# A change to a kernel

A Trainium2 kernel in Tile for eight cores. Each change is traced through the code before it is run; then its result is given, and at the end why.

## The inputs

From the reference program:

~~~python
D_MODEL = 1024
BATCH = 1
SEQ = 512
DEPTH = 1
GRID_W = 64
CTX_LEN = 256
EPS = 1e-6
N_MOD = 6
MLA_V = 128
MLA_HEADS = D_MODEL // MLA_V
MLA_NOPE = 128
MLA_ROPE = 64
MLA_QK = MLA_NOPE + MLA_ROPE
MLA_Q_RANK = 3 * D_MODEL // 4
MLA_KV_RANK = D_MODEL // 4
MLA_WIDTH = MLA_HEADS * MLA_V
ROPE_BASE = 10000.0
Q_BLOCK = 128
HG_DK = 128
HG_HEADS = D_MODEL // HG_DK
HG_DV = D_MODEL // HG_HEADS
HG_FDIM = HG_HEADS * HG_DK
HG_WIDTH = HG_HEADS * HG_DV
HG_CHUNK = 64
N_EXPERTS = 32
TOP_K = 4
D_EXPERT = D_MODEL
SWIGLU_LIMIT = 7.0
SWIGLU_ALPHA = 1.702
MOE_BLOCK = 128
IN_SPLITS = (MLA_Q_RANK, MLA_KV_RANK + MLA_ROPE, HG_FDIM, HG_FDIM, HG_FDIM, HG_WIDTH, HG_WIDTH, D_MODEL, D_MODEL)
D_IN = MLA_Q_RANK + MLA_KV_RANK + MLA_ROPE + 3 * HG_FDIM + 2 * HG_WIDTH + 2 * D_MODEL
kernel_name = 'hybrid_mla_hgrn2_moe_diffusion_block'
~~~

## The kernel

This version passes the check below. Parts that the changes do not touch are left out, as marked.

~~~python
import numpy as np
import concourse.bass as bass
from concourse import mybir
F32 = mybir.dt.float32
F16 = mybir.dt.float16
BF = mybir.dt.bfloat16
AF = mybir.ActivationFunctionType
ALU = mybir.AluOpType
AX = mybir.AxisListType
GROUPS = [list(range(8))]
EPS = 1e-6
NB = 2
NA = 8 // NB
CAP = 104
LN_EXP = "natural_log_exp_and_others"
def input_shard_spec():
    e = ("core_a", "core_b", "hbm")
    return {
        "x": (None, e, None),
        "ctx": (None, e, None),
        "c": (None, e),
        "c_ctx": (e,),
# ... lines 23 to 30 left out
def _consts():
    inv = 10000.0 ** (-np.arange(16, dtype=np.float64) / 16)
    t = np.arange(512)
    ang = np.concatenate([(t // 64)[:, None] * inv, (t % 64)[:, None] * inv], -1)
    cos, sin = np.cos(ang), np.sin(ang)
    qtab = np.concatenate([cos, cos, -sin, sin], -1).T.astype(np.float32)
    own = np.zeros((8, 96, 128), np.float32)
    for r in range(8):
        own[r, :64, :32] = cos[r * 64 : r * 64 + 64]
        own[r, :64, 32:64] = cos[r * 64 : r * 64 + 64]
        own[r, :64, 64:96] = -sin[r * 64 : r * 64 + 64]
        own[r, :64, 96:] = sin[r * 64 : r * 64 + 64]
        own[r, 64:, :64] = 1.0
    mask = np.zeros((2, 6, 32, 32), np.float32)
    for li, m in enumerate([16, 8, 4, 2, 1]):
        for s in range(32):
            for u in range(32):
                if s // (2 * m) == u // (2 * m):
                    if s % (2 * m) < m <= u % (2 * m):
                        mask[0, li, s, u] = 1
                    if u % (2 * m) < m <= s % (2 * m):
                        mask[1, li, s, u] = 1
    mask[:, 5] = np.eye(32)
    mask = np.tile(mask.transpose(2, 0, 1, 3), (4, 1, 1, 1)).reshape(128, 2 * 6 * 32)
    misc = np.zeros((128, 384), np.float32)
    misc[:, 0:128] = np.eye(128)
    misc[:, 128:256] = np.triu(np.ones((128, 128)), 1)
    misc[:, 256:384] = np.arange(1, 129)[None, :]
    s = np.arange(128)[:, None]
    t = np.arange(128)[None, :]
    dec = np.zeros((16, 128, 128), np.float32)
    dec[0] = s > t
    dec[1] = s <= t
    dec[2] = s >= t
    dec[3] = s < t
    for i, m in enumerate([64, 32, 16, 8, 4, 2]):
        b = t // (2 * m) * (2 * m)
        left = t - b < m
        dec[4 + 2 * i] = np.where(left, (s > t) & (s < b + m), (s >= b + m) & (s <= t))
        dec[5 + 2 * i] = np.where(left, (s >= t) & (s < b + m), (s >= b + m) & (s < t))
    dec = dec.transpose(1, 0, 2).reshape(128, 16 * 128)
    return [a.astype(np.float16) for a in (qtab, mask, misc, dec)] + [own.reshape(768, 128)]
def kernel(tc, ins, outs):
    nc = tc.nc
    pid = nc.partition_id()
    names = ("qtab", "mask", "misc", "dec", "own")
    consts = {n: nc.inline_tensor(a, name="c_" + n) for n, a in zip(names, _consts())}
    with nc.allow_non_contiguous_dma(reason="small strided loads"):
        _body(tc, nc, ins, outs[0], pid, consts)
def _body(tc, nc, ins, out, pid, consts):
    pe, ve, sc, gp, sy = nc.tensor, nc.vector, nc.scalar, nc.gpsimd, nc.sync
    P = tc.alloc_tile_pool(name="persist", bufs=1, side="left")
    X0 = tc.alloc_tile_pool(name="early", bufs=1, side="left")
    MA = tc.alloc_tile_pool(name="mixa", bufs=1, side="left")
    MB = tc.alloc_tile_pool(name="mixb", bufs=1, side="right")
    PS = tc.alloc_tile_pool(name="ps", bufs=2, space=bass.MemoryType.PSUM)
    def ps(tag="ps", bufs=2, dt=F32):
        return PS.tile([128, 512 if dt == F32 else 1024], dt, tag=tag, bufs=bufs, name=tag)
    def psD():
        return ps("pD", 2)
    def psA(dt=F32):
        return ps("pA", 3, dt)
    def bc(ap, shape):
        return ap.broadcast_to(shape)
    sync_dep = mybir.DependencyInfo(mybir.DependencyClass.Sync, mybir.DependencyReason.DATA)
    def gate(dma, after):
        tc.add_manual_dep(dma.ins, after.ins.name, sync_dep, reason="load order")
    stage_c = P.tile([128, 2], BF, name="stage_c")
    sc.dma_start(out=stage_c[:, 0:1], in_=ins["c"].rearrange("o p -> p o"))
    sc.dma_start(out=stage_c[:, 1:2], in_=ins["c_ctx"].rearrange("(p o) -> p o", o=1))
    x_own = X0.tile([96, 1024], BF, name="x_own")
    sy.dma_start(out=x_own[0:64, :], in_=ins["x"][0, :, :])
    sy.dma_start(out=x_own[64:96, :], in_=ins["ctx"][0, :, :])
    wmA = X0.tile([128, 2048], BF, name="wmA")
    sy.dma_start(out=wmA[:], in_=ins["w_mod"][0, :, 0:2048])
    misc = P.tile([128, 384], F16, name="misc")
    sc.dma_start(out=misc[:], in_=consts["misc"][:, :])
    ident, ltri, iota1 = misc[:, 0:128], misc[:, 128:256], misc[:, 256:384]
    gv = P.tile([128, 36], BF, name="gv")
    sc.dma_start(out=gv[:, 0:8], in_=ins["norm_mix_g"].rearrange("o (p k) -> p (o k)", k=8))
    bmod = P.tile([128, 6, 8], BF, name="bmod")
    sc.dma_start(out=bmod[:], in_=ins["b_mod"].rearrange("o (i p k) -> p (o i) k", i=6, k=8))
    gp.dma_start(out=gv[:, 32:36], in_=ins["hg_lb_logits"].rearrange("a b p -> p (a b)"))
    own_tab = P.tile([96, 128], F32, name="own_tab")
    gp.dma_start(out=own_tab[:], in_=consts["own"][bass.ds(pid * 96, 96), :])
    gp.dma_start(out=gv[:, 24:30], in_=ins["mla_q_norm_g"].rearrange("o (p k) -> p (o k)", k=6))
    gp.dma_start(out=gv[:, 30:32], in_=ins["mla_kv_norm_g"].rearrange("o (p k) -> p (o k)", k=2))
    gmix, gffn, gfin, gq, gkv = gv[:, 0:8], gv[:, 8:16], gv[:, 16:24], gv[:, 24:30], gv[:, 30:32]
    winv = ins["w_in"][0].rearrange("(p k) c -> p k c", k=8)
    wqkv = MA.tile([128, 8, 1088], BF, name="wqkv")
    wqkv_loads = [sy.dma_start(out=wqkv[:, 2 * h : 2 * h + 2, :], in_=winv[:, 2 * h : 2 * h + 2, 0:1088]) for h in range(4)]
    wh = MA.tile([128, 8, 7, 128], BF, name="wh")
    def load_wh(i):
        return sy.dma_start(out=wh[:, :, i, :], in_=winv[:, :, bass.ds(pid * 128 + (1088 + i * 1024), 128)])
    wh_loads = [load_wh(i) for i in (1, 2, 0)]
    dec = MB.tile([128, 16, 128], F16, name="dec")
    sy.dma_start(out=dec[:], in_=consts["dec"][:, :].rearrange("p (i c) -> p i c", i=16))
    wh_late = [load_wh(i) for i in (3, 4, 5, 6)]
    masks = MB.tile([128, 2, 6, 32], F16, name="masks")
    sy.dma_start(out=masks[:], in_=consts["mask"][:, :].rearrange("p (d l c) -> p d l c", d=2, l=6))
    hgg = MB.tile([128, 128], BF, name="hgg")
    sy.dma_start(out=hgg[:], in_=ins["hg_norm_g"][:, :].broadcast_to([128, 128]))
    wq = MB.tile([128, 6, 256], BF, name="wq")
    wqv = ins["w_q_b"][0].rearrange("(p k) c -> p k c", k=6)
    sy.dma_start(out=wq[:, :, 0:192], in_=wqv)
    sy.dma_start(out=wq[:, :, 192:224], in_=wqv[:, :, 160:192])
    sy.dma_start(out=wq[:, :, 224:256], in_=wqv[:, :, 128:160])
    wkv = MB.tile([128, 2, 256], BF, name="wkv")
    sy.dma_start(out=wkv[:], in_=ins["w_kv_b"][0].rearrange("(p k) c -> p k c", k=2))
    qtab = MB.tile([128, 512], F16, name="qtab")
    sy.dma_start(out=qtab[:], in_=consts["qtab"][:, :])
    wmB = X0.tile([128, 4096], BF, name="wmB")
    sy.dma_start(out=wmB[:], in_=ins["w_mod"][0, :, 2048:6144])
    sy.dma_start(out=gv[:, 8:16], in_=ins["norm_ffn_g"].rearrange("o (p k) -> p (o k)", k=8))
    sy.dma_start(out=gv[:, 16:24], in_=ins["final_norm_g"].rearrange("(p k) -> p k", k=8))
    w_rt = P.tile([128, 8, 32], BF, name="w_rt")
    sy.dma_start(out=w_rt[:], in_=ins["w_router"][0].rearrange("(p k) c -> p k c", k=8))
    b_rt = P.tile([1, 32], BF, name="b_rt")
    sy.dma_start(out=b_rt[:], in_=ins["b_router"][:, :])
    b_dn = P.tile([32, 1024], BF, name="b_dn")
    sy.dma_start(out=b_dn[:], in_=ins["b_down"].rearrange("o e c -> (o e) c"))
    b_gu = P.tile([128, 4, NA, 2 * NB], BF, name="b_gu")
    for e in range(4):
        sy.dma_start(out=b_gu[:, e], in_=ins["b_gate_up"][0, e].rearrange("(a p x) -> p a x", p=128, x=2 * NB))
    def load_gu(pool, e, tag, after=None):
        wgu = pool.tile([128, 8, 2048], BF, tag=tag, name=f"wgu{e}")
        for h in range(4):
            d = sy.dma_start(out=wgu[:, 2 * h : 2 * h + 2, :], in_=ins["w_gate_up"][0, e].rearrange("(p k) c -> p k c", k=8)[:, 2 * h : 2 * h + 2, :])
            if after is not None:
                gate(d, after)
        return wgu
    def load_dn(pool, e, tag, after=None):
        wdn = pool.tile([128, NA, NB, 1024], BF, tag=tag, name=f"wdn{e}")
        for h in range(2):
            d = sy.dma_start(out=wdn[:, 2 * h : 2 * h + 2], in_=ins["w_down"][0, e].rearrange("(a p b) c -> p a b c", p=128, b=NB)[:, 2 * h : 2 * h + 2])
            if after is not None:
                gate(d, after)
        return wdn
    sc.preload_act_table_set(LN_EXP)
    ones16 = P.tile([128, 128], F16, name="ones16")
    gp.memset(ones16[:], 1.0)
    onesbf = P.tile([128, 128], BF, name="onesbf")
    gp.memset(onesbf[:], 1.0)
    zrow = P.tile([1, 512], F16, name="zrow")
    gp.memset(zrow[:], 0.0)
    epsT = P.tile([128, 1], F32, name="epsT")
    ve.memset(epsT[:], EPS)
    identb = P.tile([128, 128], BF, name="identb")
    ve.tensor_copy(identb[:], ident)
    def sigmoid_of(dst, x, tmp):
        sc.activation(tmp, x, AF.Exp, scale=-1.0)
        sc.activation(tmp, tmp, AF.Ln, bias=1.0)
        sc.activation(dst, tmp, AF.Exp, scale=-1.0)
    def rsqrt_of(dst, ssq, n, tmp):
        sc.activation(tmp, ssq, AF.Ln, bias=epsT[0 : ssq.shape[0], :], scale=1.0 / n)
        return sc.activation(dst, tmp, AF.Exp, scale=-0.5)
    craw = P.tile([128, 2], F32, name="craw")
    ve.tensor_scalar(craw[:], stage_c[:], -40.0, None, ALU.max)
    csig = P.tile([128, 2], F32, name="csig")
    sigmoid_of(csig[:], craw[:], csig[:])
    cs = P.tile([128, 2], F16, name="cs")
# ... lines 192 to 194 left out
    for i in range(2):
        for k in range(8):
            pe.matmul(pm[:, (i * 8 + k) * 2 : (i * 8 + k) * 2 + 2], wAv[:, i, k, :], cs[:], start=True, stop=True)
    mA = P.tile([128, 32], F32, name="mA")
    mA_i = ve.tensor_copy(mA[:], pm[:, 0:32])
    for d in wqkv_loads[2:]:
        gate(d, mA_i)
    gA = P.tile([128, 8, 32], F32, name="gA")
    allgather(tc, gA, mA, "R p f -> S p R f")
    ssx = P.tile([96, 2], F32, name="ssx")
    lnx = P.tile([96, 1], F32, name="lnx")
    rsx = P.tile([96, 1], F32, name="rsx")
    junk = X0.tile([96, 1024], F16, name="junk")
    sc.activation(junk[:, 0:512], x_own[:, 0:512], AF.Square, accum_out=ssx[:, 0:1])
    ve.scalar_tensor_tensor(junk[:, 512:1024], x_own[:, 512:1024], 1.0, x_own[:, 512:1024], ALU.mult, ALU.mult, accum_out=ssx[:, 1:2])
    ve.tensor_tensor(ssx[:, 0:1], ssx[:, 0:1], ssx[:, 1:2], ALU.add)
    rsqrt_of(rsx[:], ssx[:, 0:1], 1024.0, lnx[:])
    xn = X0.tile([96, 1024], F16, name="xn")
    ve.tensor_scalar(xn[:], x_own[:], rsx[:], None, ALU.mult)
    pxn = psA(F16)
    xnv = xn[:].rearrange("t (p k) -> t k p", k=8)
    for k in range(8):
        pe.transpose(pxn[:, k * 96 : (k + 1) * 96], xnv[:, k, :], ident[0:96, 0:96])
    mods = P.tile([128, 2, 8, 2], F32, name="mods")
    ve.tensor_reduce(mods[:].rearrange("p i k v -> p (i k v)"), gA[:].rearrange("p r f -> p f r"), AX.X, ALU.add)
    ve.tensor_tensor(mods[:], mods[:], bc(bmod[:, 0:2, :].unsqueeze(3), [128, 2, 8, 2]), ALU.add)
    A1 = P.tile([128, 8, 2], F32, name="A1")
    ve.scalar_tensor_tensor(A1[:], mods[:, 1], 1.0, bc(gmix.unsqueeze(2), [128, 8, 2]), ALU.add, ALU.mult)
    hown = MA.tile([128, 8, 96], F16, name="hown")
    pxv = pxn[:, 0:768].rearrange("p (k t) -> p k t", k=8)
    for v, (a, b) in enumerate(((0, 64), (64, 96))):
        ve.tensor_tensor(hown[:, :, a:b], pxv[:, :, a:b], bc(A1[:, :, v : v + 1], [128, 8, b - a]), ALU.mult)
        hown_i = ve.tensor_tensor(hown[:, :, a:b], hown[:, :, a:b], bc(mods[:, 0, :, v : v + 1], [128, 8, b - a]), ALU.add)
    for d in wh_loads:
        gate(d, hown_i)
    hT = X0.tile([128, 8, 768], F16, name="hT")
    allgather(tc, hT, hown[:].rearrange("p k t -> p (k t)"), "R p f -> S p R f")
    hTv = hT[:].rearrange("p r (k t) -> p k r t", k=8)
    hL = MA.tile([128, 8, 512], F16, name="hL")
    hC = MA.tile([128, 8, 256], F16, name="hC")
    for k in range(8):
        ve.tensor_copy(hL[:, k, :].rearrange("p (r t) -> p r t", r=8), hTv[:, k, :, 0:64])
        sc.copy(hC[:, k, :].rearrange("p (r t) -> p r t", r=8), hTv[:, k, :, 64:96])
    pq = [psA(), psA(), ps()]
    for k in range(8):
        for j, (c0, n) in enumerate(((0, 512), (512, 512), (1024, 64))):
            pe.matmul(pq[j][0:96, 0:n], hown[:, k, :], wqkv[:, k, c0 : c0 + n], start=(k == 0), stop=(k == 7))
    ssq = MA.tile([96, 3], F32, name="ssq")
    ve.memset(ssq[:], 1.0)
    sc.activation(junk[0:64, 0:512], pq[0][0:64, 0:512], AF.Square, accum_out=ssq[0:64, 0:1])
    sc.activation(junk[0:64, 512:768], pq[1][0:64, 0:256], AF.Square, accum_out=ssq[0:64, 1:2])
    sc.activation(junk[0:96, 768:1024], pq[1][0:96, 256:512], AF.Square, accum_out=ssq[0:96, 2:3])
    ss2 = MA.tile([96, 2], F32, name="ss2")
    ve.tensor_tensor(ss2[:, 0:1], ssq[:, 0:1], ssq[:, 1:2], ALU.add)
    ve.tensor_scalar(ss2[:, 1:2], ssq[:, 2:3], 3.0, None, ALU.mult)
    rs2 = MA.tile([96, 2], F32, name="rs2")
    ln2 = MA.tile([96, 2], F32, name="ln2")
    rsqrt_of(rs2[:], ss2[:], 768.0, ln2[:])
    lat = MA.tile([96, 1152], F16, name="lat")
    sc.activation(lat[0:64, 0:512], pq[0][0:64, 0:512], AF.Copy, scale=rs2[0:64, 0:1])
    ve.tensor_scalar(lat[0:64, 512:768], pq[1][0:64, 0:256], rs2[0:64, 0:1], None, ALU.mult)
    ve.tensor_scalar(lat[0:96, 768:1024], pq[1][0:96, 256:512], rs2[0:96, 1:2], None, ALU.mult)
    kr1 = MA.tile([96, 2, 64], F32, name="kr1")
    ve.tensor_tensor(kr1[:, 0, :], pq[2][0:96, 0:64], own_tab[:, 0:64], ALU.mult)
    ve.tensor_tensor(kr1[:, 1, 0:32], pq[2][0:96, 32:64], own_tab[:, 64:96], ALU.mult)
    ve.tensor_tensor(kr1[:, 1, 32:64], pq[2][0:96, 0:32], own_tab[:, 96:128], ALU.mult)
    for h in range(2):
        ve.tensor_tensor(lat[:, 1024 + 64 * h : 1088 + 64 * h], kr1[:, 0, :], kr1[:, 1, :], ALU.add)
    snd = MA.tile([128, 672], F16, name="snd")
    pt = psA(F16)
    lqv = lat[0:64, 0:768].rearrange("t (p k) -> t k p", k=6)
    for k in range(6):
        pe.transpose(pt[:, k * 64 : (k + 1) * 64], lqv[:, k, :], ident[0:64, 0:64])
    lkv = lat[0:96, 768:1024].rearrange("t (p k) -> t k p", k=2)
    for k in range(2):
        pe.transpose(pt[:, 384 + k * 96 : 480 + k * 96], lkv[:, k, :], ident[0:96, 0:96])
    pe.transpose(pt[:, 576:672], lat[0:96, 1024:1152], ident[0:96, 0:96])
    ve.tensor_tensor(snd[:, 0:384].rearrange("p (k t) -> p k t", k=6), pt[:, 0:384].rearrange("p (k t) -> p k t", k=6), bc(gq.unsqueeze(2), [128, 6, 64]), ALU.mult)
    ve.tensor_tensor(snd[:, 384:576].rearrange("p (k t) -> p k t", k=2), pt[:, 384:576].rearrange("p (k t) -> p k t", k=2), bc(gkv.unsqueeze(2), [128, 2, 96]), ALU.mult)
    snd_i = sc.copy(snd[:, 576:672], pt[:, 576:672])
    for d in wh_late:
        gate(d, snd_i)
    G = MB.tile([128, 8, 672], F16, name="G")
    g_i = allgather(tc, G, snd, "R p f -> S p R f")
    pt = ps(dt=BF)
    xov = x_own[:].rearrange("t (p k) -> t k p", k=8)
    for k in range(8):
        pe.transpose(pt[:, k * 64 : (k + 1) * 64], xov[0:64, k, :], identb[0:64, 0:64])
    xoT = P.tile([128, 8, 64], F32, name="xoT")
    ve.tensor_copy(xoT[:], pt[:, 0:512].rearrange("p (k c) -> p k c", k=8))
    lbd = P.tile([128, 2], F32, name="lbd")
    lgv = gv[:, 32:36].rearrange("p (d two) -> p d two", two=2)
    ve.tensor_tensor(lbd[:], lgv[:, :, 0], lgv[:, :, 1], ALU.subtract)
    ve.tensor_scalar(lbd[:], lbd[:], -40.0, None, ALU.max)
    lb = P.tile([128, 2], F32, name="lb")
    sigmoid_of(lb[:], lbd[:], lb[:])
    def lat_tok(k):
        return hL[:, k, :]
    def ctx_tok(k):
        return hC[:, k, :]
    kk, ff, gtok = [], [], []
    for d in range(2):
        z = MB.tile([128, 768], F32, tag="zt", bufs=3, name="z")
        for lo, hi, tok in ((0, 512, lat_tok), (512, 768, ctx_tok)):
            p = ps()
            for k in range(8):
                pe.matmul(p[:, 0 : hi - lo], wh[:, k, 1 + d, :], tok(k), start=(k == 0), stop=(k == 7))
            ve.tensor_scalar(z[:, lo:hi], p[:, 0 : hi - lo], -40.0, None, ALU.max)
        l1 = MB.tile([128, 768], F32, tag="zt", bufs=3, name="l1")
        sc.activation(z[:], z[:], AF.Exp, scale=-1.0)
        sc.activation(l1[:], z[:], AF.Ln, bias=1.0)
        sc.activation(z[:], z[:], AF.Ln, bias=1.0, scale=lb[:, d : d + 1])
        g16 = MB.tile([128, 768], F16, name=f"g16{d}")
        ve.tensor_tensor(g16[:], z[:], l1[:], ALU.subtract)
        f_ = MB.tile([128, 768], F16, name=f"ff{d}")
        fx = l1
        sc.activation(fx[:], g16[:], AF.Exp)
        k_ = MB.tile([128, 768], F16, name=f"kk{d}")
        ve.tensor_scalar(k_[:], fx[:], -1.0, 1.0, ALU.mult, ALU.add)
        ve.tensor_copy(f_[:, 0:512], fx[:, 0:512])
        pt = psA(F16)
        for j in range(6):
            pe.transpose(pt[:, j * 128 : (j + 1) * 128], g16[:, j * 128 : (j + 1) * 128], ident)
        gt = MB.tile([128, 6, 128], F16, name=f"gt{d}")
        ve.tensor_copy(gt[:].rearrange("p a b -> p (a b)"), pt[:, 0:768])
        kk.append(k_)
        ff.append(f_)
# ... lines 322 to 325 left out
    zq = MB.tile([128, 512], F32, tag="zt", bufs=3, name="zq")
    ve.tensor_scalar(zq[:], pq_[:], -40.0, None, ALU.max)
    sq_ = MB.tile([128, 512], F32, tag="zt", bufs=3, name="sq")
    sigmoid_of(sq_[:], zq[:], sq_[:])
    qT = MB.tile([128, 512], F16, name="qT")
    ve.scalar_tensor_tensor(qT[:], pq_[:], 128.0 ** -0.5, sq_[:], ALU.mult, ALU.mult)
    vv = MB.tile([128, 6, 128], F16, name="vv")
    s7 = MB.tile([128, 4, 128], F16, name="s7")
    G8 = MB.tile([128, 4, 128], F16, name="G8")
    for t in (4, 5, 0, 1, 2, 3):
# ... lines 336 to 342 left out
        else:
            sc.copy(vv[:, t, :], p[:, 0:128])
            raw = MB.tile([128, 384], F32, tag="raw", bufs=2, name="raw")
            ve.tensor_scalar(raw[:], p[:, 128:512], -40.0, None, ALU.max)
            sgt = MB.tile([128, 384], F32, tag="sgt", bufs=2, name="sgt")
            sigmoid_of(sgt[:], raw[:], sgt[:])
            gp.tensor_copy(s7[:, t, :], sgt[:, 128:256])
            gp.tensor_tensor(raw[:, 0:128], raw[:, 0:128], sgt[:, 0:128], ALU.mult)
            gp.tensor_tensor(raw[:, 128:256], sgt[:, 256:384], hgg[:], ALU.mult)
            gp.tensor_tensor(G8[:, t, :], raw[:, 0:128], raw[:, 128:256], ALU.mult)
    pm = ps()
    wBv = wmB[:].rearrange("q (i p k) -> q i k p", i=4, k=8)
    for i in range(4):
        for k in range(8):
            pe.matmul(pm[:, i * 8 + k : i * 8 + k + 1], wBv[:, i, k, :], cs[:, 0:1], start=True, stop=True)
    mB = P.tile([128, 32], F32, name="mB")
    ve.tensor_copy(mB[:], pm[:, 0:32])
    gB = P.tile([128, 8, 32], F32, name="gB")
    allgather(tc, gB, mB, "R p f -> S p R f")
    MA.release()
    X0.release()
    E0 = tc.alloc_tile_pool(name="e0", bufs=1, side="left", reuse_waits="tile")
    LB = tc.alloc_tile_pool(name="lb", bufs=1, side="left", reuse_waits="tile")
    qn = MB.tile([128, 512], F16, name="qn")
    qr = MB.tile([128, 512], F16, name="qr")
    for c in range(2):
        p = psA()
        for k in range(6):
            pe.matmul(p[:], wq[:, k, c * 128 : (c + 1) * 128], G[:, :, k * 64 : (k + 1) * 64], start=(k == 0), stop=(k == 5))
        if c == 0:
            sc.copy(qn[:], p[:])
        else:
            ve.tensor_tensor(qr[:], p[:], qtab[:], ALU.mult)
    gus, dns = {}, {}
    gus[0] = load_gu(E0, 0, "gu", after=g_i)
    w_out_t = LB.tile([128, NA, NB, 1024], BF, tag="wo", name="w_out")
    w_out = w_out_t[:].rearrange("p a b c -> p (a b) c")
    for h in range(2):
        d = sy.dma_start(out=w_out[:, 4 * h : 4 * h + 4, :], in_=ins["w_out"][0].rearrange("(k p) c -> p k c", p=128)[:, 4 * h : 4 * h + 4, :])
        gate(d, g_i)
    dns[0] = load_dn(LB, 0, "dn0", after=g_i)
    gus[1] = load_gu(LB, 1, "gu1", after=g_i)
    kvT = MB.tile([128, 2, 8, 96], F16, name="kvT")
    for k in range(2):
        ve.tensor_copy(kvT[:, k], G[:, :, 384 + k * 96 : 480 + k * 96])
    kn = MB.tile([128, 768], F16, name="kn")
    for h in range(2):
        p = psA()
        for k in range(2):
            pe.matmul(p[:, 0:384], wkv[:, k, 0:128], kvT[:, k, 4 * h : 4 * h + 4, :].rearrange("p r c -> p (r c)"), start=(k == 0), stop=(k == 1))
        sc.copy(kn[:, h * 384 : (h + 1) * 384], p[:, 0:384])
    va = MB.tile([128, 6, 128], F16, name="va")
    for h in range(2):
        p = psA()
        for t in range(3):
            for k in range(2):
                pe.matmul(p[:, t * 128 : (t + 1) * 128], kvT[:, k].rearrange("p r c -> p (r c)")[:, (h * 3 + t) * 128 : (h * 3 + t + 1) * 128], wkv[:, k, 128:256], start=(k == 0), stop=(k == 1))
        ve.tensor_copy(va[:, 3 * h : 3 * h + 3, :].rearrange("p a b -> p (a b)"), p[:, 0:384])
    SCL = 192.0 ** -0.5
    ya = MB.tile([128, 4, 128], F32, name="ya")
    def attention(j):
        s2 = [psA(), psA()]
        for h in range(2):
            pe.matmul(s2[h][:, 0:384], qn[:, j * 128 : (j + 1) * 128], kn[:, h * 384 : (h + 1) * 384], start=True, stop=False)
            pe.matmul(s2[h][:, 0:384], qr[:, j * 128 : (j + 1) * 128], G[:, 4 * h : 4 * h + 4, 576:672], start=False, stop=True)
        mx = MB.tile([128, 4], F32, tag="mx", bufs=2, name="mx")
        for h in range(2):
            ve.reduce_max(mx[:, h : h + 1], s2[h][:, 0:384], axis=AX.X)
        ve.tensor_scalar(mx[:, 2:3], mx[:, 0:1], mx[:, 1:2], -SCL, ALU.max, ALU.mult)
        pp = MB.tile([128, 768], F16, tag="pp", bufs=2, name="pp")
        sm = MB.tile([128, 4], F32, tag="sm", bufs=2, name="sm")
        for h in range(2):
            sc.activation(pp[:, h * 384 : (h + 1) * 384], s2[h][:, 0:384], AF.Exp, scale=SCL, bias=mx[:, 2:3], accum_out=sm[:, h : h + 1])
        ve.tensor_tensor(sm[:, 2:3], sm[:, 0:1], sm[:, 1:2], ALU.add)
        ve.reciprocal(sm[:, 3:4], sm[:, 2:3])
        pt = psA(F16)
        for t in range(6):
            pe.transpose(pt[:, t * 128 : (t + 1) * 128], pp[:, t * 128 : (t + 1) * 128], ident)
        pT = MB.tile([128, 768], F16, tag="pT", bufs=2, name="pT")
        ve.tensor_copy(pT[:], pt[:, 0:768])
        py = psA()
        for t in range(6):
            pe.matmul(py[:, 0:128], pT[:, t * 128 : (t + 1) * 128], va[:, t, :], start=(t == 0), stop=(t == 5))
        ve.scalar_tensor_tensor(ya[:, j, :], py[:, 0:128], sm[:, 3:4], s7[:, j, :], ALU.mult, ALU.mult)
    GT, LE, GE, LT = (dec[:, i, :] for i in range(4))
    XS, S0, Ao = [], [], []
    pAi = ps("pZ", 1)
    pe.matmul(pAi[:], zrow[0:1, 0:128], zrow[0:1, :], start=True, stop=False)
    pAv = pAi[:].rearrange("p (j c) -> p j c", j=4)
    def decay_mm(p, gt, terms):
        for o, lst in enumerate(terms):
            for n, (j, w) in enumerate(lst):
                pe.matmul(p[:, o * 128 : (o + 1) * 128], gt[:, j, :], w, start=(n == 0), stop=(n == len(lst) - 1))
    def direction(d):
# ... lines 437 to 442 left out
        ec = MB.tile([128, 256], F16, tag="ec", bufs=1, name="ec")
        sc.activation(ec[:], p[:, 0:256], AF.Exp)
        kd = MB.tile([128, 256], F16, tag="kd", bufs=1, name="kd")
        ve.tensor_tensor(kd[:], ec[:], kk[d][:, 512:768], ALU.mult)
        pt = ps(dt=F16)
        for j in range(2):
            pe.transpose(pt[:, j * 128 : (j + 1) * 128], kd[:, j * 128 : (j + 1) * 128], ident)
        kdT = MB.tile([128, 256], F16, tag="kdT", bufs=1, name="kdT")
# ... lines 451 to 454 left out
        s0 = MB.tile([128, 128], F16, name=f"S0{d}")
# ... lines 456 to 462 left out
        es = MB.tile([128, 512], F16, tag="EX", bufs=2, name="es")
        sc.activation(es[:], p[:], AF.Exp)
        xs = MB.tile([128, 512], F16, name=f"XS{d}")
        ve.tensor_tensor(xs[:], es[:], qT[:], ALU.mult)
        XS.append(xs)
        ao = MB.tile([128, 3, 256], F16, name=f"Ao{d}")
        Ao.append(ao)
        L_, R_ = (GT, LE) if d == 0 else (GE, LT)
        X = {}
        for li, m in enumerate([256, 128, 64, 32, 16, 8, 4, 2]):
# ... lines 473 to 480 left out
            EX = MB.tile([128, 512], F16, tag="EX", bufs=2, name="EX")
            sc.activation(EX[:], p[:], AF.Exp)
            x_ = MB.tile([128, 512], F16, tag="X", bufs=6, name="X")
            def half(ap, h):
                return ap.rearrange("p (b h j) -> p b h j", h=2, j=m)[:, :, h, :]
            for h in range(2):
# ... lines 487 to 511 left out
        x1 = MB.tile([128, 512], F16, tag="X1", bufs=1, name="X1")
        ve.tensor_tensor(x1[:], qT[:], ff[d][:, 0:512], ALU.mult)
        MT = MB.tile([128, 6, 4, 32], F16, tag="MT", bufs=1, name="MT")
# ... lines 515 to 538 left out
    Ai = MB.tile([128, 512], F16, name="Ai")
# ... lines 540 to 553 left out
    sso = MB.tile([128, 4], F32, name="sso")
    junko = MB.tile([128, 512], F16, tag="EX", bufs=2, name="junko")
    for j in range(4):
        sc.activation(junko[:, j * 128 : (j + 1) * 128], pO[:, j * 128 : (j + 1) * 128], AF.Square, accum_out=sso[:, j : j + 1])
    lno = MB.tile([128, 4], F32, name="lno")
    rso = MB.tile([128, 4], F32, name="rso")
    rsqrt_of(rso[:], sso[:], 128.0, lno[:])
    yT = MB.tile([128, 512], F16, name="yT")
    y16 = MB.tile([128, 512], F16, name="y16")
    ZH = MB.tile([128, 512], F32, tag="zt", bufs=3, name="ZH")
# ... lines 564 to 570 left out
    yA = MB.tile([128, 8, 64], F16, name="yA")
    alltoall(tc, yA, yT[:].rearrange("p (s f) -> p s f", s=8), "R p S f -> S p R f")
    mod4 = P.tile([128, 4, 8], F32, name="mod4")
    ve.tensor_reduce(mod4[:].rearrange("p i k -> p (i k)"), gB[:].rearrange("p r f -> p f r"), AX.X, ALU.add)
    ve.tensor_tensor(mod4[:], mod4[:], bmod[:, 2:6, :], ALU.add)
    A4 = P.tile([128, 8], F32, name="A4")
# ... lines 577 to 582 left out
    x2T = P.tile([128, 8, 64], F32, name="x2T")
    sqb = P.tile([128, 8, 64], BF, name="sqb")
# ... lines 585 to 591 left out
    ln3 = P.tile([128, 64], F32, name="ln3")
    rs3 = P.tile([128, 64], F32, name="rs3")
    rsqrt_of(rs3[:], pss[:, 0:64], 1024.0, ln3[:])
    h2t = MB.tile([128, 8, 64], F32, tag="zt", bufs=3, name="h2t")
    ve.tensor_tensor(h2t[:], x2T[:], bc(rs3[:].unsqueeze(1), [128, 8, 64]), ALU.mult)
    h2T = P.tile([128, 8, 64], F16, name="h2T")
    ve.tensor_tensor(h2t[:], h2t[:], bc(A4[:].unsqueeze(2), [128, 8, 64]), ALU.mult)
    ve.tensor_tensor(h2T[:], h2t[:], bc(mod4[:, 1, :].unsqueeze(2), [128, 8, 64]), ALU.add)
    pt = psA(F16)
    for dt in range(8):
        pe.transpose(pt[0:64, dt * 128 : (dt + 1) * 128], h2T[:, dt, :], ident)
    hs = P.tile([64, 1024], F16, name="hs")
# ... lines 604 to 606 left out
    W = tc.alloc_tile_pool(name="moe", bufs=1, side="right", reuse_waits="tile")
    H = W.tile([128, 4, 1024], F16, name="H")
# ... lines 609 to 613 left out
    lg = P.tile([64, 32], F32, name="lg")
    ve.tensor_copy(lg[:], plg[0:64, 0:32])
    m8 = P.tile([64, 8], F32, name="m8")
    ve.max(m8[:], lg[:])
    i8 = P.tile([64, 8], mybir.dt.uint32, name="i8")
    ve.max_index(i8[:], m8[:], lg[:])
    i8f = P.tile([64, 4], F32, name="i8f")
    ve.tensor_copy(i8f[:], i8[:, 0:4])
    nm = P.tile([64, 1], F32, name="nm")
    ve.tensor_scalar(nm[:], m8[:, 0:1], -1.0, None, ALU.mult)
    pr = P.tile([64, 8], F32, name="pr")
# ... lines 625 to 627 left out
    i0 = P.tile([64, 32], F32, name="i0")
    ve.tensor_scalar(i0[:], iota1[0:64, 0:32], -1.0, None, ALU.add)
    oh = P.tile([64, 4, 32], F32, name="oh")
# ... lines 631 to 633 left out
    pwo = P.tile([64, 32], F16, name="pwo")
# ... lines 635 to 637 left out
    pwT = P.tile([32, 64], F16, name="pwT")
    ve.tensor_copy(pwT[:], ptw[0:32, 0:64])
    PW = P.tile([128, 4, 32], F16, name="PW")
    allgather(tc, PW, pwo, "R (q p) f -> S (R p) q f", sizes=dict(q=4, p=16))
    pw = W.tile([128, 4, 4], F16, name="pw")
# ... lines 643 to 648 left out
    mk = W.tile([128, 4, 4], F16, name="mk")
# ... lines 650 to 655 left out
    posm = W.tile([128, 4, 4], F32, name="posm")
    ve.scalar_tensor_tensor(posm[:].rearrange("p q e -> p (q e)"), pv, 1.0, mk[:].rearrange("p q e -> p (q e)"), ALU.add, ALU.mult)
    Ps, PTs = [], []
    prs = W.tile([CAP, 4], F32, name="prs")
    b_guf = W.tile([128, 4, NA, 2 * NB], F32, name="b_guf")
    gp.tensor_copy(b_guf[:], b_gu[:])
    for e in range(4):
        pe_t = W.tile([128, 4, CAP], F16, name=f"P{e}")
# ... lines 664 to 667 left out
    def slot_tables(e):
        ppr = ps()
        for q in range(4):
            pe.matmul(ppr[0:CAP, 0:1], Ps[e][:, q, :], pw[:, q, e : e + 1], start=(q == 0), stop=(q == 3))
        ve.tensor_copy(prs[:, e : e + 1], ppr[0:CAP, 0:1])
        pt = psA(F16)
        for q in range(4):
            pe.transpose(pt[0:CAP, q * 128 : (q + 1) * 128], Ps[e][:, q, :], ident)
        ptt = W.tile([CAP, 512], F16, name=f"PT{e}")
        ve.tensor_copy(ptt[:], pt[0:CAP, 0:512])
        PTs.append(ptt)
    yw = []
    for e in range(4):
# ... lines 681 to 685 left out
        hsel = W.tile([128, 8, CAP], F16, tag="hsel", bufs=2, name="hsel")
# ... lines 687 to 694 left out
        actT = W.tile([128, 8, CAP], F16, tag="actT", bufs=2, name="actT")
        for hf in range(2):
# ... lines 697 to 703 left out
            xg = W.tile([128, 4, CAP], F16, tag="xg", bufs=2, name="xg")
            xu = W.tile([128, 4, CAP], F16, tag="xu", bufs=2, name="xu")
# ... lines 706 to 709 left out
            sgm = W.tile([128, 4, CAP], F16, tag="sgm", bufs=2, name="sgm")
# ... lines 711 to 714 left out
        y_ = W.tile([CAP, 2, 512], F16, name=f"yw{e}")
# ... lines 716 to 720 left out
    T = tc.alloc_tile_pool(name="tail", bufs=1, side="left", reuse_waits="tile")
    x3T = T.tile([128, 8, 64], F32, name="x3T")
    sq3 = T.tile([128, 8, 64], BF, name="sq3")
# ... lines 724 to 726 left out
    for h in range(2):
        down(pe, ve, sc, ps, dns[3], actT, prs, yw[3], 3, h)
        Z = T.tile([128, 8, 256], F16, name=f"Z{h}")
# ... lines 730 to 736 left out
        RZ = T.tile([128, 8, 256], F16, name=f"RZ{h}")
# ... lines 738 to 753 left out
    ln5 = T.tile([128, 64], F32, name="ln5")
    rs5 = T.tile([128, 64], F32, name="rs5")
    rsqrt_of(rs5[:], pss[:, 0:64], 1024.0, ln5[:])
    o32 = T.tile([128, 8, 64], F32, name="o32")
    ve.tensor_tensor(o32[:], x3T[:], bc(gfin.unsqueeze(2), [128, 8, 64]), ALU.mult)
    o16 = T.tile([128, 8, 64], BF, name="o16")
    ve.tensor_tensor(o16[:], o32[:], bc(rs5[:].unsqueeze(1), [128, 8, 64]), ALU.mult)
    pt = psA(BF)
    for dt in range(8):
        pe.transpose(pt[0:64, dt * 128 : (dt + 1) * 128], o16[:, dt, :], identb[:])
    osb = T.tile([64, 1024], BF, name="osb")
    ve.tensor_copy(osb[:].rearrange("t (p k) -> t k p", k=8), pt[0:64, :].rearrange("t (k p) -> t k p", k=8))
    OG = T.tile([128, 4, 1024], BF, name="OG")
# ... lines 767 to 773 left out
    PS.release()
def down(pe, ve, sc, ps, wdn, actT, prs, y_, e, h):
    p = ps()
    for m in range(8):
        a, b = divmod(m, NB)
        pe.matmul(p[0:CAP, :], actT[:, m, :], wdn[:, a, b, :].rearrange("q (p k) -> q p k", k=8)[:, :, 4 * h : 4 * h + 4], start=(m == 0), stop=(m == 7))
    if h == 0:
        sc.activation(y_[:, h, :], p[0:CAP, :], AF.Copy, scale=prs[:, e : e + 1])
    else:
        ve.tensor_scalar(y_[:, h, :], p[0:CAP, :], prs[:, e : e + 1], None, ALU.mult)
def _coll(tc, dst, src, **kw):
    with tc.collective(replica_groups=GROUPS, shared_outs=[dst], sems=1, stream=dst.tensor.name) as cc:
        inc = cc.remote_dma_broadcast_einops(dst, src, remote_sem=cc.sems[0], **kw)
        return cc.wait_inc(cc.sems[0], inc, acquire=[dst])
def allgather(tc, dst, src, pattern, sizes=None):
    return _coll(tc, dst[:], src if isinstance(src, bass.AP) else src[:], repeat=pattern, sizes=sizes)
def alltoall(tc, dst, src, pattern):
    return _coll(tc, dst[:], src, rearrange=pattern)
~~~

## The check

Each version is built for the chip and then run in the instruction-level simulator with its race detector on. The run must end, and the outputs must be finite and agree with the reference within bounds. A version can fail by a data race, a semaphore race, a deadlock, NaN or inf, wrong values, a read of memory that it has not written, or a refusal by the build. The simulator fills memory that was never written with NaN and refuses most reads of bytes that still belong to an earlier tile. Tile gives a tile its slot at its first write; tiles of one tag take their slots in the order in which the code first writes them, while other ready work may be reordered; a deadlock over slots is found when the kernel is built.

## Change 1, to the kernel above

~~~diff
--- before.py
+++ after.py
@@ -69,11 +69,12 @@
         dec[4 + 2 * i] = np.where(left, (s > t) & (s < b + m), (s >= b + m) & (s <= t))
         dec[5 + 2 * i] = np.where(left, (s >= t) & (s < b + m), (s >= b + m) & (s < t))
     dec = dec.transpose(1, 0, 2).reshape(128, 16 * 128)
-    return [a.astype(np.float16) for a in (qtab, mask, misc, dec)] + [own.reshape(768, 128)]
+    sel = np.eye(8, dtype=np.float32).reshape(64, 1)
+    return [a.astype(np.float16) for a in (qtab, mask, misc, dec, sel)] + [own.reshape(768, 128)]
 def kernel(tc, ins, outs):
     nc = tc.nc
     pid = nc.partition_id()
-    names = ("qtab", "mask", "misc", "dec", "own")
+    names = ("qtab", "mask", "misc", "dec", "sel", "own")
     consts = {n: nc.inline_tensor(a, name="c_" + n) for n, a in zip(names, _consts())}
     with nc.allow_non_contiguous_dma(reason="small strided loads"):
         _body(tc, nc, ins, outs[0], pid, consts)
@@ -113,30 +114,37 @@
     gp.dma_start(out=gv[:, 32:36], in_=ins["hg_lb_logits"].rearrange("a b p -> p (a b)"))
     own_tab = P.tile([96, 128], F32, name="own_tab")
     gp.dma_start(out=own_tab[:], in_=consts["own"][bass.ds(pid * 96, 96), :])
-    gp.dma_start(out=gv[:, 24:30], in_=ins["mla_q_norm_g"].rearrange("o (p k) -> p (o k)", k=6))
-    gp.dma_start(out=gv[:, 30:32], in_=ins["mla_kv_norm_g"].rearrange("o (p k) -> p (o k)", k=2))
-    gmix, gffn, gfin, gq, gkv = gv[:, 0:8], gv[:, 8:16], gv[:, 16:24], gv[:, 24:30], gv[:, 30:32]
+    gall = P.tile([8, 128], BF, name="gall")
+    gp.dma_start(out=gall[0:6, :], in_=ins["mla_q_norm_g"].rearrange("o (k p) -> (o k) p", k=6))
+    gp.dma_start(out=gall[6:8, :], in_=ins["mla_kv_norm_g"].rearrange("o (k p) -> (o k) p", k=2))
+    sel = P.tile([8, 1], F16, name="sel")
+    gp.dma_start(out=sel[:], in_=consts["sel"][bass.ds(pid * 8, 8), :])
+    gmix, gffn, gfin = gv[:, 0:8], gv[:, 8:16], gv[:, 16:24]
     winv = ins["w_in"][0].rearrange("(p k) c -> p k c", k=8)
-    wqkv = MA.tile([128, 8, 1088], BF, name="wqkv")
-    wqkv_loads = [sy.dma_start(out=wqkv[:, 2 * h : 2 * h + 2, :], in_=winv[:, 2 * h : 2 * h + 2, 0:1088]) for h in range(4)]
     wh = MA.tile([128, 8, 7, 128], BF, name="wh")
     def load_wh(i):
         return sy.dma_start(out=wh[:, :, i, :], in_=winv[:, :, bass.ds(pid * 128 + (1088 + i * 1024), 128)])
-    wh_loads = [load_wh(i) for i in (1, 2, 0)]
+    load_wh(1)
+    wl = MA.tile([128, 8, 128], BF, name="wl")
+    sy.dma_start(out=wl[:], in_=winv[:, :, bass.ds(pid * 128, 128)])
+    load_wh(2)
+    wkr = MA.tile([128, 8, 64], BF, name="wkr")
+    sy.dma_start(out=wkr[:], in_=winv[:, :, 1024:1088])
+    wh_late = [load_wh(0)]
     dec = MB.tile([128, 16, 128], F16, name="dec")
-    sy.dma_start(out=dec[:], in_=consts["dec"][:, :].rearrange("p (i c) -> p i c", i=16))
-    wh_late = [load_wh(i) for i in (3, 4, 5, 6)]
+    wh_late.append(sy.dma_start(out=dec[:], in_=consts["dec"][:, :].rearrange("p (i c) -> p i c", i=16)))
+    wh_late += [load_wh(i) for i in (3, 4, 5, 6)]
     masks = MB.tile([128, 2, 6, 32], F16, name="masks")
     sy.dma_start(out=masks[:], in_=consts["mask"][:, :].rearrange("p (d l c) -> p d l c", d=2, l=6))
     hgg = MB.tile([128, 128], BF, name="hgg")
     sy.dma_start(out=hgg[:], in_=ins["hg_norm_g"][:, :].broadcast_to([128, 128]))
     wq = MB.tile([128, 6, 256], BF, name="wq")
-    wqv = ins["w_q_b"][0].rearrange("(p k) c -> p k c", k=6)
+    wqv = ins["w_q_b"][0].rearrange("(k p) c -> p k c", k=6)
     sy.dma_start(out=wq[:, :, 0:192], in_=wqv)
     sy.dma_start(out=wq[:, :, 192:224], in_=wqv[:, :, 160:192])
     sy.dma_start(out=wq[:, :, 224:256], in_=wqv[:, :, 128:160])
     wkv = MB.tile([128, 2, 256], BF, name="wkv")
-    sy.dma_start(out=wkv[:], in_=ins["w_kv_b"][0].rearrange("(p k) c -> p k c", k=2))
+    sy.dma_start(out=wkv[:], in_=ins["w_kv_b"][0].rearrange("(k p) c -> p k c", k=2))
     qtab = MB.tile([128, 512], F16, name="qtab")
     sy.dma_start(out=qtab[:], in_=consts["qtab"][:, :])
     wmB = X0.tile([128, 4096], BF, name="wmB")
@@ -197,8 +205,6 @@
             pe.matmul(pm[:, (i * 8 + k) * 2 : (i * 8 + k) * 2 + 2], wAv[:, i, k, :], cs[:], start=True, stop=True)
     mA = P.tile([128, 32], F32, name="mA")
     mA_i = ve.tensor_copy(mA[:], pm[:, 0:32])
-    for d in wqkv_loads[2:]:
-        gate(d, mA_i)
     gA = P.tile([128, 8, 32], F32, name="gA")
     allgather(tc, gA, mA, "R p f -> S p R f")
     ssx = P.tile([96, 2], F32, name="ssx")
@@ -225,7 +231,7 @@
     for v, (a, b) in enumerate(((0, 64), (64, 96))):
         ve.tensor_tensor(hown[:, :, a:b], pxv[:, :, a:b], bc(A1[:, :, v : v + 1], [128, 8, b - a]), ALU.mult)
         hown_i = ve.tensor_tensor(hown[:, :, a:b], hown[:, :, a:b], bc(mods[:, 0, :, v : v + 1], [128, 8, b - a]), ALU.add)
-    for d in wh_loads:
+    for d in wh_late:
         gate(d, hown_i)
     hT = X0.tile([128, 8, 768], F16, name="hT")
     allgather(tc, hT, hown[:].rearrange("p k t -> p (k t)"), "R p f -> S p R f")
@@ -235,47 +241,21 @@
     for k in range(8):
         ve.tensor_copy(hL[:, k, :].rearrange("p (r t) -> p r t", r=8), hTv[:, k, :, 0:64])
         sc.copy(hC[:, k, :].rearrange("p (r t) -> p r t", r=8), hTv[:, k, :, 64:96])
-    pq = [psA(), psA(), ps()]
+    snd32 = MA.tile([128, 438], F32, name="snd32")
+    snd = snd32[:].bitcast(F16)
+    pkr = ps()
     for k in range(8):
-        for j, (c0, n) in enumerate(((0, 512), (512, 512), (1024, 64))):
-            pe.matmul(pq[j][0:96, 0:n], hown[:, k, :], wqkv[:, k, c0 : c0 + n], start=(k == 0), stop=(k == 7))
-    ssq = MA.tile([96, 3], F32, name="ssq")
-    ve.memset(ssq[:], 1.0)
-    sc.activation(junk[0:64, 0:512], pq[0][0:64, 0:512], AF.Square, accum_out=ssq[0:64, 0:1])
-    sc.activation(junk[0:64, 512:768], pq[1][0:64, 0:256], AF.Square, accum_out=ssq[0:64, 1:2])
-    sc.activation(junk[0:96, 768:1024], pq[1][0:96, 256:512], AF.Square, accum_out=ssq[0:96, 2:3])
-    ss2 = MA.tile([96, 2], F32, name="ss2")
-    ve.tensor_tensor(ss2[:, 0:1], ssq[:, 0:1], ssq[:, 1:2], ALU.add)
-    ve.tensor_scalar(ss2[:, 1:2], ssq[:, 2:3], 3.0, None, ALU.mult)
-    rs2 = MA.tile([96, 2], F32, name="rs2")
-    ln2 = MA.tile([96, 2], F32, name="ln2")
-    rsqrt_of(rs2[:], ss2[:], 768.0, ln2[:])
-    lat = MA.tile([96, 1152], F16, name="lat")
-    sc.activation(lat[0:64, 0:512], pq[0][0:64, 0:512], AF.Copy, scale=rs2[0:64, 0:1])
-    ve.tensor_scalar(lat[0:64, 512:768], pq[1][0:64, 0:256], rs2[0:64, 0:1], None, ALU.mult)
-    ve.tensor_scalar(lat[0:96, 768:1024], pq[1][0:96, 256:512], rs2[0:96, 1:2], None, ALU.mult)
+        pe.matmul(pkr[0:96, 0:64], hown[:, k, :], wkr[:, k, :], start=(k == 0), stop=(k == 7))
     kr1 = MA.tile([96, 2, 64], F32, name="kr1")
-    ve.tensor_tensor(kr1[:, 0, :], pq[2][0:96, 0:64], own_tab[:, 0:64], ALU.mult)
-    ve.tensor_tensor(kr1[:, 1, 0:32], pq[2][0:96, 32:64], own_tab[:, 64:96], ALU.mult)
-    ve.tensor_tensor(kr1[:, 1, 32:64], pq[2][0:96, 0:32], own_tab[:, 96:128], ALU.mult)
+    ve.tensor_tensor(kr1[:, 0, :], pkr[0:96, 0:64], own_tab[:, 0:64], ALU.mult)
+    ve.tensor_tensor(kr1[:, 1, 0:32], pkr[0:96, 32:64], own_tab[:, 64:96], ALU.mult)
+    ve.tensor_tensor(kr1[:, 1, 32:64], pkr[0:96, 0:32], own_tab[:, 96:128], ALU.mult)
+    kr2 = MA.tile([96, 128], F16, name="kr2")
     for h in range(2):
-        ve.tensor_tensor(lat[:, 1024 + 64 * h : 1088 + 64 * h], kr1[:, 0, :], kr1[:, 1, :], ALU.add)
-    snd = MA.tile([128, 672], F16, name="snd")
-    pt = psA(F16)
-    lqv = lat[0:64, 0:768].rearrange("t (p k) -> t k p", k=6)
-    for k in range(6):
-        pe.transpose(pt[:, k * 64 : (k + 1) * 64], lqv[:, k, :], ident[0:64, 0:64])
-    lkv = lat[0:96, 768:1024].rearrange("t (p k) -> t k p", k=2)
-    for k in range(2):
-        pe.transpose(pt[:, 384 + k * 96 : 480 + k * 96], lkv[:, k, :], ident[0:96, 0:96])
-    pe.transpose(pt[:, 576:672], lat[0:96, 1024:1152], ident[0:96, 0:96])
-    ve.tensor_tensor(snd[:, 0:384].rearrange("p (k t) -> p k t", k=6), pt[:, 0:384].rearrange("p (k t) -> p k t", k=6), bc(gq.unsqueeze(2), [128, 6, 64]), ALU.mult)
-    ve.tensor_tensor(snd[:, 384:576].rearrange("p (k t) -> p k t", k=2), pt[:, 384:576].rearrange("p (k t) -> p k t", k=2), bc(gkv.unsqueeze(2), [128, 2, 96]), ALU.mult)
-    snd_i = sc.copy(snd[:, 576:672], pt[:, 576:672])
-    for d in wh_late:
-        gate(d, snd_i)
-    G = MB.tile([128, 8, 672], F16, name="G")
-    g_i = allgather(tc, G, snd, "R p f -> S p R f")
+        ve.tensor_tensor(kr2[:, 64 * h : 64 * h + 64], kr1[:, 0, :], kr1[:, 1, :], ALU.add)
+    pt = ps(dt=F16)
+    pe.transpose(pt[:, 0:96], kr2[:], ident[0:96, 0:96])
+    ve.tensor_copy(snd[:, 768:864], pt[:, 0:96])
     pt = ps(dt=BF)
     xov = x_own[:].rearrange("t (p k) -> t k p", k=8)
     for k in range(8):
@@ -292,8 +272,29 @@
         return hL[:, k, :]
     def ctx_tok(k):
         return hC[:, k, :]
+    def latents():
+        pg_ = psA()
+        pe.matmul(pg_[:, 0:1], gall[:], sel[:], start=True, stop=True)
+        gown = MA.tile([128, 1], F32, name="gown")
+        ve.tensor_copy(gown[:], pg_[:, 0:1])
+        sql = MA.tile([128, 768], BF, name="sql")
+        for lo, hi, tok in ((0, 512, lat_tok), (512, 768, ctx_tok)):
+            p = psA()
+            for k in range(8):
+                pe.matmul(p[:, 0 : hi - lo], wl[:, k, :], tok(k), start=(k == 0), stop=(k == 7))
+            sc.activation(sql[:, lo:hi], p[:, 0 : hi - lo], AF.Square)
+            ve.tensor_scalar(snd[:, lo:hi], p[:, 0 : hi - lo], gown[:], None, ALU.mult)
+        pm_ = psA()
+        for t in range(6):
+            pe.matmul(pm_[:, t : t + 1], sql[:, t * 128 : (t + 1) * 128], onesbf[:, 0:1], start=True, stop=True)
+        ve.tensor_copy(snd[:, 864:876].bitcast(F32), pm_[:, 0:6])
+    G32 = MB.tile([128, 8, 438], F32, name="G32")
+    G = G32[:].bitcast(F16)
     kk, ff, gtok = [], [], []
     for d in range(2):
+        if d == 1:
+            latents()
+            g_i = allgather(tc, G32, snd32, "R p f -> S p R f")
         z = MB.tile([128, 768], F32, tag="zt", bufs=3, name="z")
         for lo, hi, tok in ((0, 512, lat_tok), (512, 768, ctx_tok)):
             p = ps()
@@ -368,7 +369,7 @@
     for c in range(2):
         p = psA()
         for k in range(6):
-            pe.matmul(p[:], wq[:, k, c * 128 : (c + 1) * 128], G[:, :, k * 64 : (k + 1) * 64], start=(k == 0), stop=(k == 5))
+            pe.matmul(p[:], wq[:, k, c * 128 : (c + 1) * 128], G[:, k, 0:512], start=(k == 0), stop=(k == 5))
         if c == 0:
             sc.copy(qn[:], p[:])
         else:
@@ -382,37 +383,53 @@
         gate(d, g_i)
     dns[0] = load_dn(LB, 0, "dn0", after=g_i)
     gus[1] = load_gu(LB, 1, "gu1", after=g_i)
-    kvT = MB.tile([128, 2, 8, 96], F16, name="kvT")
-    for k in range(2):
-        ve.tensor_copy(kvT[:, k], G[:, :, 384 + k * 96 : 480 + k * 96])
+    sums = MB.tile([128, 10], F32, name="sums")
+    Gs = G[:, :, 864:876].bitcast(F32)
+    ve.tensor_reduce(sums[:, 0:4], Gs[:, 0:6, 0:4].rearrange("p r t -> p t r"), AX.X, ALU.add)
+    ve.tensor_tensor(sums[:, 4:10], Gs[:, 6, :], Gs[:, 7, :], ALU.add)
+    ve.tensor_scalar(sums[:, 4:10], sums[:, 4:10], 3.0, None, ALU.mult)
+    lnk = MB.tile([128, 10], F32, name="lnk")
+    rsk = MB.tile([128, 10], F32, name="rsk")
+    rsqrt_of(rsk[:], sums[:], 768.0, lnk[:])
+    SCL = 192.0 ** -0.5
+    qsc = MB.tile([128, 2, 4], F32, name="qsc")
+    ve.tensor_scalar(qsc[:, 0, :], rsk[:, 0:4], SCL, None, ALU.mult)
+    ve.tensor_scalar(qsc[:, 1, :], rsk[:, 0:4], -SCL, None, ALU.mult)
+    dg = MB.tile([128, 768], F16, tag="pp", bufs=2, name="dg")
+    for t in range(6):
+        ve.tensor_scalar(dg[:, t * 128 : (t + 1) * 128], ident, rsk[:, 4 + t : 5 + t], None, ALU.mult)
+    rsr = MB.tile([128, 768], F16, tag="pT", bufs=2, name="rsr")
     kn = MB.tile([128, 768], F16, name="kn")
-    for h in range(2):
+    for lo, hi in ((0, 512), (512, 768)):
+        p = psA()
+        pe.matmul(p[:, 0 : hi - lo], ones16[:], dg[:, lo:hi], start=True, stop=True)
+        sc.copy(rsr[:, lo:hi], p[:, 0 : hi - lo])
         p = psA()
         for k in range(2):
-            pe.matmul(p[:, 0:384], wkv[:, k, 0:128], kvT[:, k, 4 * h : 4 * h + 4, :].rearrange("p r c -> p (r c)"), start=(k == 0), stop=(k == 1))
-        sc.copy(kn[:, h * 384 : (h + 1) * 384], p[:, 0:384])
+            pe.matmul(p[:, 0 : hi - lo], wkv[:, k, 0:128], G[:, 6 + k, lo:hi], start=(k == 0), stop=(k == 1))
+        ve.tensor_tensor(kn[:, lo:hi], p[:, 0 : hi - lo], rsr[:, lo:hi], ALU.mult)
     va = MB.tile([128, 6, 128], F16, name="va")
-    for h in range(2):
+    for t0, n in ((0, 4), (4, 2)):
         p = psA()
-        for t in range(3):
+        for t in range(n):
             for k in range(2):
-                pe.matmul(p[:, t * 128 : (t + 1) * 128], kvT[:, k].rearrange("p r c -> p (r c)")[:, (h * 3 + t) * 128 : (h * 3 + t + 1) * 128], wkv[:, k, 128:256], start=(k == 0), stop=(k == 1))
-        ve.tensor_copy(va[:, 3 * h : 3 * h + 3, :].rearrange("p a b -> p (a b)"), p[:, 0:384])
-    SCL = 192.0 ** -0.5
+                pe.matmul(p[:, t * 128 : (t + 1) * 128], G[:, 6 + k, (t0 + t) * 128 : (t0 + t + 1) * 128], wkv[:, k, 128:256], start=(k == 0), stop=(k == 1))
+        ve.tensor_tensor(va[:, t0 : t0 + n, :], p[:, 0 : n * 128].rearrange("p (a b) -> p a b", a=n), bc(rsk[:, 4 + t0 : 4 + t0 + n].unsqueeze(2), [128, n, 128]), ALU.mult)
     ya = MB.tile([128, 4, 128], F32, name="ya")
     def attention(j):
         s2 = [psA(), psA()]
-        for h in range(2):
-            pe.matmul(s2[h][:, 0:384], qn[:, j * 128 : (j + 1) * 128], kn[:, h * 384 : (h + 1) * 384], start=True, stop=False)
-            pe.matmul(s2[h][:, 0:384], qr[:, j * 128 : (j + 1) * 128], G[:, 4 * h : 4 * h + 4, 576:672], start=False, stop=True)
+        spans = ((0, 512, 0, 64), (512, 768, 64, 96))
+        for h, (lo, hi, ra, rb) in enumerate(spans):
+            pe.matmul(s2[h][:, 0 : hi - lo], qn[:, j * 128 : (j + 1) * 128], kn[:, lo:hi], start=True, stop=False)
+            pe.matmul(s2[h][:, 0 : hi - lo], qr[:, j * 128 : (j + 1) * 128], G[:, :, 768 + ra : 768 + rb], start=False, stop=True)
         mx = MB.tile([128, 4], F32, tag="mx", bufs=2, name="mx")
-        for h in range(2):
-            ve.reduce_max(mx[:, h : h + 1], s2[h][:, 0:384], axis=AX.X)
-        ve.tensor_scalar(mx[:, 2:3], mx[:, 0:1], mx[:, 1:2], -SCL, ALU.max, ALU.mult)
+        for h, (lo, hi, _, _) in enumerate(spans):
+            ve.reduce_max(mx[:, h : h + 1], s2[h][:, 0 : hi - lo], axis=AX.X)
+        ve.tensor_scalar(mx[:, 2:3], mx[:, 0:1], mx[:, 1:2], qsc[:, 1, j : j + 1], ALU.max, ALU.mult)
         pp = MB.tile([128, 768], F16, tag="pp", bufs=2, name="pp")
         sm = MB.tile([128, 4], F32, tag="sm", bufs=2, name="sm")
-        for h in range(2):
-            sc.activation(pp[:, h * 384 : (h + 1) * 384], s2[h][:, 0:384], AF.Exp, scale=SCL, bias=mx[:, 2:3], accum_out=sm[:, h : h + 1])
+        for h, (lo, hi, _, _) in enumerate(spans):
+            sc.activation(pp[:, lo:hi], s2[h][:, 0 : hi - lo], AF.Exp, scale=qsc[:, 0, j : j + 1], bias=mx[:, 2:3], accum_out=sm[:, h : h + 1])
         ve.tensor_tensor(sm[:, 2:3], sm[:, 0:1], sm[:, 1:2], ALU.add)
         ve.reciprocal(sm[:, 3:4], sm[:, 2:3])
         pt = psA(F16)
~~~

### Trace

1. The hunks, in order.
- `_consts`, `names`: adds constant `sel` [64,1] F16 between `dec` and `own`.
- Loads: `gall` [8,128] BF and `sel` [8,1] in P; `gv[:, 24:32]` is no longer loaded. `wqkv` goes; `wl` [128,8,128] and `wkr` [128,8,64] enter MA. `wh` 0 and `dec` join the late loads. `w_q_b` and `w_kv_b` are read as `(k p)`.
- Gates: the `wqkv_loads` gate goes; `wh_late` now waits for `hown_i`.
- The latent projection on own tokens, its norms, transposes and first gather go. Rope keys use `pkr`, `kr2` and a `ps` transpose into `snd[:, 768:864]`.
- `latents()` (tag `pA`, MA tiles `gown`, `sql`) and the gather of `G32` run at the start of `d == 1`.
- Query projection reads `G[:, k, 0:512]`.
- `sums`, `rsk`, `qsc`, `dg`, `rsr`; `kn`, `va` and `attention` use spans 512 and 256.

2. Are constants and names paired? The returned list is qtab, mask, misc, dec, sel, own; `names` has that order. `np.eye(8).reshape(64, 1)` puts row pid at entries 8*pid..8*pid+7. Core 0 reads rows 0..7 with a one at 0; core 3 reads 24..31 with a one at 27, local 3; core 7 reads 56..63 with a one at local 7. Paired.

3. What does `gown` hold? `gall` rows 0..5 are q-norm blocks of 128 and rows 6..7 kv-norm blocks; both DMAs cover all eight rows. The matmul contracts 8 partitions from partition 0, stationary [8,128], moving [8,1], giving `gall[pid, p]`. BF against F16 is the pairing also in `wAv` with `cs`, and the output is one fp32 column. `gown` copies it as F32. It is a legal pointer scalar.

4. Does `wl` match that block? Column start is pid*128: core 0 has 0..127, core 5 has 640..767 (last q block), core 6 has 768..895, core 7 has 896..1023. Rope columns 1024..1087 go to `wkr`. Rank k holds latent row k*128+p, and both weight views are now `(k p)`. The old `(p k)` view left no reader, since `gq` and `gkv` are deleted with their only printed users.

5. Is every byte of the payload written? 438 F32 is 876 F16. `latents()` writes 0:512 and 512:768 on 128 partitions; the transpose of `kr2` [96,128] writes 128 partitions by 96 columns at 768:864; `snd[:, 864:876]` is six F32 words at byte 1728, a multiple of 4. 768+96+12 = 876. The gather sends all of it, and each rank r fills `G32[:, r, :]`. No unwritten column remains.

6. Do token orders agree? `hL` is r*64+t, so 512 latent tokens; `hC` is r*32+t, so 256 context tokens. `snd` therefore holds tokens 0..511 then 512..767. Rope keys stay per rank: `G[:, :, 768:832]` is 8*64 = 512 in order (r,t), and `G[:, :, 832:864]` is 8*32 = 256. For h=0, lo:hi is 0:512 against ra:rb 0:64; for h=1, 512:768 against 64:96. Both matmuls of each score bank have equal widths, at most 512 fp32, one bank. The first has `start=True` and covers all the columns the second accumulates. Keys line up.

7. Statistics. `sql` is the square before the gain, as RMS norm requires. For t=0, the matmul gives on partition m the sum over 128 channels of token m; t=3 covers 384..511; t=5 covers 640..767. Each writes its own column of `pm_` as a finished group, so the Trainium skill's rule that a `first_mm` clears bits and not data (PSUM page) leaves earlier columns intact. `Gs[:, 0:6, 0:4]` sums six q ranks for four query tiles; ranks 6 and 7 give six kv columns. Times 3 over 768 equals over 256. Columns 0..3 and 4..9 of `sums` are all written before `rsqrt_of`.

8. Is the deferred query norm correct? `qn` and `qr` are linear in the latent, so the scale factors out per query. Query tile j has tokens on partitions, and `qsc[:, 0, j]` carries SCL*rs for those tokens. The bias is max times `qsc[:, 1, j]`, which is minus the same positive scale; the exponent stays at or below zero apart from rounding. Both pointer scalars of `tensor_scalar` are F32. Rope keys were never normed and are not now. The identity holds at j=0, 1 and 3.

9. Keys and values. `dg` tile t is the identity times `rsk[:, 4+t]`; all-ones contraction puts rs of token t*128+n in column n on every partition. `kn` spans 0:512 and 512:768 multiply PSUM by SBUF `rsr`, one PSUM input only. `va` puts tokens on partitions: t0=0,n=4 uses `rsk` 4..7, t0=4,n=2 uses 8..9. The transposed `pp` tile t contracts with `va[:, t]` in the same order. Values agree in form.

10. Precision. Latents travel in F16 before normalisation. Could that overflow? The inputs are normed activations through a projection of 1024 terms; the printed lines give no weight scale, but the old F32 PSUM was normalised to the same order only if the latent rms is moderate. No line shows a large one. Square sums are fp32 with BF16 terms, about 0.4 percent independent rounding per term, averaging out over 256 or more terms.

11. Slots. `latents()` takes four `pA` turns with three buffers; each earlier one has its readers inside the function (`gown` copy; Square and multiply), so turn 4 can take a slot that one of them has freed. `dg` and `rsr` each occupy one of two `pp`, `pT` slots; their last readers precede attention's reuse. `pkr` and `pt` alternate on `ps`, with readers that depend only on `wkr`, `hown` and `own_tab`. No cycle.

12. Can the gates loop? `hown_i` needs the `gA` gather, from `wmA`, queued before every gated load. `load_wh(1)`, `wl`, `load_wh(2)` and `wkr` are ahead of the first gated load. Late loads wait on `hown_i`, which needs none of them. `g_i` needs `wl`, `hL`, `hC`, `gall`, `sel`, `wkr`, `own_tab`; the expert loads gated on it feed none of these. Removing `snd_i` removes only that delay: consumers of `wh` and `dec` still depend on their DMA data.

13. Lifetime of `snd32`, in MA, released later: the gather reads it, and its receive wait is `g_i`. The release depends on all accessors including the send. `G32` is a one-buffer tile in MB with no prior occupant, so early remote writes hit no earlier tile. Views of `snd` and `G` are bitcasts of the same tiles; the waits then follow the tile's bytes.

14. Space. MA shrinks by over 17 KB. In the later phase MB gains 3264 for `G32`, loses 3072 for `kvT`, and gains about 220 in small tiles; P gains about 288. Net growth is near 0.7 KB. The total is not formed here; printed tiles together with 96 KiB of expert weights do come fairly near the 208 KiB, so some risk stays.

15. Weighing: no printed line yields a fault. The riskiest new access is the F32 reading of `G[:, :, 864:876]`, closed by the aligned write `ve.tensor_copy(snd[:, 864:876].bitcast(F32), pm_[:, 0:6])` and the full-row gather. Residual doubts are space and the bitcast views. The forecast is a pass.

Verdict before the run: it passes the check (chance of passing: 80 in 100).

### Result

The version passed the check.

## Why change 1 passed

A near version produced NaN or inf:

~~~text
concourse.bass_interp.WorkerFailure: Worker process crashed during simulation: 1 (exit code 1), 2 (exit code 1), 3 (exit code 1), 4 (exit code 1), 5 (exit code 1), 6 (exit code 1), 7 (exit code 1), 8 (exit code 1)
Worker 1 raised bass_rust.NonfiniteError: snd_277 has 22 nan elements, 0.019620433789954338%
(The other workers' errors are in this exception's `raised`, and on stderr.)
~~~

From that version to this one:

~~~diff
--- before.py
+++ after.py
@@ -242,5 +242,6 @@
         ve.tensor_copy(hL[:, k, :].rearrange("p (r t) -> p r t", r=8), hTv[:, k, :, 0:64])
         sc.copy(hC[:, k, :].rearrange("p (r t) -> p r t", r=8), hTv[:, k, :, 64:96])
-    snd = MA.tile([128, 876], F16, name="snd")
+    snd32 = MA.tile([128, 438], F32, name="snd32")
+    snd = snd32[:].bitcast(F16)
     pkr = ps()
     for k in range(8):
@@ -288,10 +289,11 @@
             pe.matmul(pm_[:, t : t + 1], sql[:, t * 128 : (t + 1) * 128], onesbf[:, 0:1], start=True, stop=True)
         ve.tensor_copy(snd[:, 864:876].bitcast(F32), pm_[:, 0:6])
-    G = MB.tile([128, 8, 876], F16, name="G")
+    G32 = MB.tile([128, 8, 438], F32, name="G32")
+    G = G32[:].bitcast(F16)
     kk, ff, gtok = [], [], []
     for d in range(2):
         if d == 1:
             latents()
-            g_i = allgather(tc, G, snd, "R p f -> S p R f")
+            g_i = allgather(tc, G32, snd32, "R p f -> S p R f")
         z = MB.tile([128, 768], F32, tag="zt", bufs=3, name="z")
         for lo, hi, tok in ((0, 512, lat_tok), (512, 768, ctx_tok)):
~~~

The change packs six fp32 sums per partition into the payload that carries F16 latents. The declared dtype of the buffer is where that could most easily have broken. `snd32 = MA.tile([128, 438], F32, name="snd32")` keeps it right, with `G32` on the receiving side and `snd`, `G` as bitcast views.

The near version declared `snd` as F16 with 876 columns. Its message names `snd_277` with 22 NaN elements, 0.01962 percent. 22 of 128 * 876 = 112128 is that figure, so the count was taken over the whole tile as F16. The NaNs are likely the low halves of the fp32 sums in columns 864 to 875: mantissa bits that happen to spell an F16 NaN. A high half would need an enormous sum.

Read as F32, the sums are finite numbers. A pair of finite F16 latents cannot make an F32 NaN or inf either, because the F32 exponent would be all ones only if the upper F16's exponent were too.

The rule comes from the message's count and from the repair, which changes the declared dtype and with it the dtype in which the gather reads the tile: finiteness is judged in the dtype of the view through which the bytes are read, which is the declared dtype here because the gather reads the tile without a bitcast. The bytes are identical in both versions, so the near failure looks like the checker's alone; no chip run shows it. The arithmetic holds as well: rank k supplies row k*128+p, matching `(k p)`, and the query scale is applied per token in `qsc`.

The trace in hindsight. The forecast was right, but only partly for the deciding reason. Steps 5 and 7 established coverage and statistics. Step 15 picked the right bytes, yet closed them by "the aligned write"; alignment also held in the near version. What matters is that the gather reads these bytes through an F32 view, `snd32` without a bitcast.

Step 14 is false: "MA shrinks by over 17 KB". `wqkv` alone is 17408 bytes, but about 6.6 KB is added and 3.7 KB more removed, leaving about 14.5 KB.

Step 10's "about 0.4 percent" is right as a bound: BF16 has 8 significant bits, so rounding to nearest errs by at most 2^-8, about 0.4 percent.

Step 10's range doubt rested on unseen weight scales, and step 14's space doubt on a total that was not formed. The result settles both for this check's inputs.

To carry over. When fp32 values are packed with F16 data in one tile, check the dtype of each view through which they are read, in which the simulator tests finiteness, and whether each packed bit pattern is finite in it; alignment and full coverage do not settle that.
